# A change to a kernel

A Trainium2 kernel in raw Bass. Each change is traced through the code before it is run; then its result is given, and at the end why.

## The inputs

From the reference program:

~~~python
D_MODEL = 1024
BATCH = 1
SEQ = 256
DEPTH = 1
N_MIXERS = 2
RMS_EPS = 1e-6
GN_EPS = 1e-6
NEG_INF = -1e30
NSA_HEADS = 16
NSA_HEAD_DIM = 64
NSA_KV_GROUPS = 4
NSA_Q_PER_GROUP = NSA_HEADS // NSA_KV_GROUPS
NSA_WIDTH = NSA_HEADS * NSA_HEAD_DIM
NSA_KV_WIDTH = NSA_KV_GROUPS * NSA_HEAD_DIM
CMP_BLOCK = 32
CMP_STRIDE = 16
CMP_HIDDEN = 256
SLC_BLOCK = 64
SLC_TOPN = 16
SLC_Q_BLOCK = 32
WIN_SIZE = 512
WIN_Q_BLOCK = 128
FORCED_SCORE = 1e3
NSA_PROJ = NSA_WIDTH + 6 * NSA_KV_WIDTH + 3 * NSA_HEADS + 3 * NSA_WIDTH
REL_BUCKETS = 32
REL_MAX_DIST = 128
RET_HEADS = 4
RET_QK_DIM = 256
RET_V_DIM = 512
RET_QK_WIDTH = RET_HEADS * RET_QK_DIM
RET_WIDTH = RET_HEADS * RET_V_DIM
RET_CHUNK = 128
ROPE_BASE = 10000.0
RET_PROJ = 2 * RET_QK_WIDTH + 2 * RET_WIDTH
DEPTH_2 = 2
D_MIX = D_MODEL
SB_WIDTH = D_MIX // 2
CONV_WIDTH = D_MIX - SB_WIDTH
SB_HEAD_DIM = 64
SB_HEADS = SB_WIDTH // SB_HEAD_DIM
CONV_K = 3
Q_BLOCK = 128
D_FF = 7 * D_MODEL // 2
N_EXPERTS = 8
TOP_K = 2
def setup_inputs(seed=0):
    out = dict(first_inputs(seed))
    for name, value in second_inputs(seed + 1).items():
        if name != "x":
            out[name + "_2"] = value
    return out
def setup_inputs(seed=0):
    import zlib
    import numpy as np
    out = dict(_drawn_inputs(seed))
    spreads = {}
    factors = {'q_norm_g_2': 5.585,
     'k_norm_g_2': 4.736,
     'conv_b_2': 3.216,
     'attn_out_g_2': 2.892,
     'ple_norm_g_2': 81.075,
     'conv_out_g_2': 3.533,
     'ffn_norm_g_2': 4.069}
    for name, (base, spread) in spreads.items():
        noise = np.random.default_rng([zlib.crc32(name.encode()), seed]).standard_normal(out[name].shape)
        drawn = base * np.exp(spread * noise) if base else spread * noise
        out[name] = __import__('jax').numpy.asarray(drawn.astype(out[name].dtype))
    for name, factor in factors.items():
        out[name] = (out[name] * factor).astype(out[name].dtype)
    return out
~~~

## The kernel

This version passes the check below. Parts that the changes do not touch are left out, as marked.

~~~python
from contextlib import ExitStack
import numpy as np
import concourse.bass as bass
from concourse import mybir
F32 = mybir.dt.float32
F32R = mybir.dt.float32r
I32 = mybir.dt.int32
U32 = mybir.dt.uint32
ALU = mybir.AluOpType
ACT = mybir.ActivationFunctionType
AX = mybir.AxisListType.X
P = 128
S = 256
NT = S // P
D = 1024
KD = D // P
NB = 512
KU = 4
NH, DH, NG = 16, 64, 4
# ... lines 20 to 30 left out
NFB = FF // NB
NE = 8
EPS = 1e-6
RAW = 6
SPL = 3
AHEAD = SPL - 1
UNITS_ROUND = 2 * NFB * 2 + FF // (KU * P) * 2
# ... lines 38 to 50 left out
    def block(m, c0, n=NB, kt=KD):
        return [(m, k, min(KU, kt - k), c0, n) for k in range(0, kt, KU)]
# ... lines 53 to 76 left out
    before = nsa + mix(0) + ffn("dense_w1_2", "dense_w3_2", "dense_w2_2") + ple(0) + mix(1)
    return before, ffn("moe_w1_2", "moe_w3_2", "moe_w2_2"), ple(1)
def first_unit_of():
    at, out = 0, {}
# ... lines 81 to 87 left out
def build(nc, t, out):
    U = first_unit_of()
    B = {}
# ... lines 91 to 94 left out
        B[name] = nblk
# ... lines 96 to 107 left out
    before, per_round, after = weight_units()
    assert len(before) == U["ffn1"] and len(per_round) == UNITS_ROUND
    with ExitStack() as ctx:
        def sb(name, shape, dt=F32, scope=ctx):
            return scope.enter_context(nc.sbuf_tensor(name, shape, dt))
        def fill(name, used, scope=ctx):
            used = -(-used // 32) * 32
            if used % LINE:
                sb(name, [P, (LINE - used % LINE) // 4], scope=scope)
        fill("front", FRONT)
        raw = sb("raw", [P, RAW, KU * NB])
        whi = sb("whi", [P, SPL, KU * NB], F32R)
        wlo = sb("wlo", [P, SPL, KU * NB], F32R)
        h = sb("h", [P, NT, D])
        tok = sb("tok", [P, NT, D])
        xh = sb("xh", [P, KD, S], F32R)
        xl = sb("xl", [P, KD, S], F32R)
        con = sb("con", [P, SMALL_WORDS])
        fill("con_end", 4 * SMALL_WORDS)
# ... lines 127 to 133 stand in the diff
        ogain = part("ogain").rearrange("p (i k) -> p i k", k=KD)
# ... lines 135 to 145 stand in the diff
                XW = 2 * (CB // 2) * NG * NC_
                XT = XW + P - NG * NC_
                xw = sb("xw", [P, XT], scope=a)
            bias = sb("bias", [P, NH, S], scope=nsa)
# ... lines 150 to 202 left out
        with ExitStack() as ff:
# ... lines 204 to 206 left out
            with ExitStack() as a:
                hTh = sb("hTh", [P, FF // P, S], F32R, scope=a)
                hTl = sb("hTl", [P, FF // P, S], F32R, scope=a)
                zeros = sb("zeros", [P, D], scope=a)
# ... lines 211 to 227 stand in the diff
                ends = sb("ends", [P, 2, NT], scope=a)
                rowi = sb("rowi", [P, 2, NT], U32, scope=a)
# ... lines 230 to 235 stand in the diff
            with ExitStack() as a:
                ptTh = sb("ptTh", [P, 2, S], F32R, scope=a)
# ... lines 238 to 240 left out
        ps = ctx.enter_context(nc.psum_tensor("ps", [P, 8, NB], F32))
# ... lines 242 to 245 left out
        def sem(name, each_round=0):
            per[name] = each_round
            return ctx.enter_context(nc.semaphore(name))
        unit_loaded = [sem(f"unit_loaded{s}", 16 * UNITS_ROUND // RAW) for s in range(RAW)]
        high_done, low_done, half_used = (sem(n, 2 * UNITS_ROUND) for n in ("high_done", "low_done", "half_used"))
        banks_free = [sem(f"banks_free{i}", BLOCKS_ROUND // 2) for i in range(2)]
        hidden_turned, hidden_high, hidden_low = (
            sem(n, NFB) for n in ("hidden_turned", "hidden_high", "hidden_low"))
        act_step, dve_step = sem("act_step"), sem("dve_step")
        gate_made = sem("gate_made")
        hidden_made = sem("hidden_made")
        pick_done = sem("pick_done")
        zeros_set = sem("zeros_set")
        rows_cleared = sem("rows_cleared")
        rows_ready = sem("rows_ready")
# ... lines 261 to 263 left out
        last_stored = [sem(f"last_stored{half}") for half in range(2)]
# ... lines 265 to 273 stand in the diff
        h_turned = sem("h_turned")
# ... lines 275 to 295 left out
        logit_shift = sem("logit_shift")
        root_done = sem("root_done")
        factor_done = sem("factor_done")
# ... lines 299 to 303 left out
        xh_done = sem("xh_done")
# ... lines 305 to 328 left out
        ln_done = sem("ln_done")
# ... lines 330 to 337 stand in the diff
        slots_counted = sem("slots_counted")
        h_normed = sem("h_normed")
# ... lines 340 to 343 left out
        xl_done = sem("xl_done")
# ... lines 345 to 356 left out
        mix_squares = sem("mix_squares")
# ... lines 358 to 365 stand in the diff
            def at(self, semaphore, n):
                k = per[semaphore.name]
                return n if self.r is None or not k else self.r * k + n
# ... lines 369 to 371 left out
            def freed(self, b):
                count = len([x for x in range(b % 2, b + 1, 2) if x not in z_blocks])
                return self.at(banks_free[b % 2], count)
        def pair(b):
            return 2 * (b % 2)
        dense_diag, dense_cols = tok[:, 0, 0:S], tok[:, 0, S:2 * S]
        def turned_place(k, j):
            if k == 3:
                bank = 4 + j // KU + 2 * (j % KU // 2)
            else:
                bank = 4 + j // 2
# ... lines 383 to 388 stand in the diff
            return st[:, 8 + T:9 + T]
        def unit_columns(v, post):
            if (v >= U["ffn1"]) != post:
                return KU * NB if v >= U["o1"] else before[v][2] * before[v][4]
            _, _, nk, _, n = after[v - U["ffn1"]] if post else before[v]
# ... lines 394 to 398 left out
        def _(sp):
# ... lines 400 to 416 left out
            def store(half, n, semaphore):
                sp.wait_ge(y_copied, g.at(y_copied, 2))
                sp.dma_start(y_dram[half][bass.ds(n, 1)].rearrange("a p n -> p (a n)"),
                             yo[:, half * NB:(half + 1) * NB]).then_inc(semaphore, 16)
            def round_loads(r, e):
                g.r = r
                for j, unit in enumerate(per_round):
                    load(U["ffn1"] + j, unit, e)
                    if j == NFB:
                        for half in range(2):
# ... lines 427 to 433 stand in the diff
                round_loads(r, r)
            g.r = None
            sp.wait_ge(rounds_known, 1)
            rounds = sp.value_load(nround[0:1, 0:1], min_val=NE, max_val=2 * NE)
# ... lines 438 to 453 left out
        def _(pool):
# ... lines 455 to 469 left out
            for i in range(2):
                pool.wait_ge(mixl_done, 2 * i + 2)
                small(p_loaded, pt_in[:], t["pt"][i])
                if i == 0:
# ... lines 474 to 476 left out
                    pool.dma_start(tokens_dram.rearrange("a p d -> p a d"),
                                   zeros[:].unsqueeze(1).broadcast_to([P, 2 * NE + 1, D])).then_inc(rows_cleared, 16)
                    for half in range(2):
# ... lines 480 to 485 stand in the diff
                for k in range(2):
                    pool.indirect_dma_start(tokens_dram.rearrange("a p d -> (a p) d"),
                                            bass.IndirectOffsetOnAxis(ap=rowi[:, k, T:T + 1], axis=0),
                                            tok[:, T, :], None).then_inc(dispatched, 16)
# ... lines 490 to 498 left out
        def _(act):
            g = Prog()
            def step(ins):
                g.n += 1
                ins.then_inc(act_step, 1)
                act.wait_ge(act_step, g.n)
            AC = nc.scalar.activation
            def split_to(u):
                while g.split <= u:
                    v = g.split
                    n = unit_columns(v, g.post)
                    act.wait_ge(unit_loaded[v % RAW], g.at(unit_loaded[v % RAW], 16 * (v // RAW + 1)))
                    for half in range(2):
                        if v >= SPL:
                            last = half if unit_columns(v - SPL, g.post) == n else 1
                            act.wait_ge(half_used, g.at(half_used, 2 * (v - SPL) + last + 1))
                        c = slice(half * n // 2, (half + 1) * n // 2)
                        AC(whi[:, v % SPL, c], raw[:, v % RAW, c], ACT.Copy).then_inc(high_done, 1)
                    g.split += 1
            def root(k):
# ... lines 519 to 522 left out
                AC(st[:, 2:4], st[:, 0:2], ACT.Sqrt, scale=1.0 / D, bias=epst[:, 0:1])\
                    .then_inc(root_done, 1)
            def turned_high(k, half):
                act.wait_ge(h_turned, 2 * k + half - 1)
# ... lines 527 to 532 stand in the diff
                split_to(u + 1)
                turned_high(k, 1)
                root(k)
# ... lines 536 to 664 left out
                def turn(f):
                    act.wait_ge(hidden_turned, g.at(hidden_turned, f + 1))
                    AC(mTh[:, f * KU:(f + 1) * KU, :], ps[:, 6 + f % 2, :].rearrange("p (k n) -> p k n", k=KU),
                       ACT.Copy).then_inc(hidden_high, 1)
# ... lines 669 to 682 left out
            def mix(i):
# ... lines 684 to 737 left out
                for j in range(2):
                    ins = AC(xh[:, mix_tile(2 + j), :].rearrange("p (t n) -> p t n", t=NT), pv_place(j), ACT.Copy,
                             scale=ogain[:, i, 2 + j:3 + j])
# ... lines 741 to 746 left out
            def ple(i):
                ub, bb = U[f"ple{i}"], B[f"ple{i}"]
                start(3 * i + 3, ub)
                for j in range(2):
# ... lines 751 to 753 left out
                    if j == 0:
                        act.wait_ge(p_loaded, 16 * (i + 1))
                        AC(ptTh[:], pt_in[:], ACT.Copy).then_inc(ph_done, 1)
                split_to(ub + 5)
            act.wait_ge(con_loaded, 16)
            mix(0)
# ... lines 760 to 778 stand in the diff
            with act.Fori(0, rounds) as r:
                g.r = r
                expert(lambda: split_gathered(1))
                for half in range(2):
                    act.wait_ge(rows_stored[half], g.at(rows_stored[half], 16))
                for half in range(2):
                    act.wait_ge(half_used, g.at(half_used, 2 * (U["ffn1"] + UNITS_ROUND - 1 + half)))
                    AC(yo[:, half * NB:(half + 1) * NB], ps[:, 4 + half, :], ACT.Copy).then_inc(y_copied, 1)
# ... lines 787 to 792 left out
        def _(dve):
            g = Prog()
            def step(ins):
                g.n += 1
                ins.then_inc(dve_step, 1)
                dve.wait_ge(dve_step, g.n)
            V = nc.vector
            def split_to(u):
                while g.split <= u:
                    v = g.split
                    n = unit_columns(v, g.post)
                    for half in range(2):
                        dve.wait_ge(high_done, g.at(high_done, 2 * v + half + 1))
                        c = slice(half * n // 2, (half + 1) * n // 2)
                        V.tensor_tensor(wlo[:, v % SPL, c], raw[:, v % RAW, c], whi[:, v % SPL, c].bitcast(F32),
                                        ALU.subtract).then_inc(low_done, 1)
                    g.split += 1
            def invert_root(k):
# ... lines 811 to 822 stand in the diff
                    ins = V.scalar_tensor_tensor(out=xl[:, j, :], in0=xt[:, j, :], scalar=gains[:, 0, j:j + 1],
                                                 in1=xh[:, j, :].bitcast(F32), op0=ALU.mult, op1=ALU.subtract)
                ins.then_inc(xl_done, 1)
# ... lines 826 to 1038 left out
                def turn(f):
                    dve.wait_ge(hidden_high, g.at(hidden_high, NFB + f + 1))
                    k = slice(f * KU, (f + 1) * KU)
                    V.tensor_tensor(mTl[:, k, :], ps[:, 6 + f % 2, :].rearrange("p (k n) -> p k n", k=KU),
                                    mTh[:, k, :].bitcast(F32), ALU.subtract).then_inc(hidden_low, 1)
# ... lines 1044 to 1063 left out
            def mix(i):
# ... lines 1065 to 1146 left out
                def add_part(b):
                    j = (b - B[f"o{i}"]) % 2
                    dve.wait_ge(half_used, g.through(b))
                    for T in range(NT):
                        c = slice(j * NB, (j + 1) * NB)
# ... lines 1152 to 1157 stand in the diff
                dve.wait_ge(mix_sums, 2 * i + 1)
                V.tensor_copy(st[:, 24:26], ps[:, pair(B[f"o{i}"] + 1), 0:NT]).then_inc(conv_sums_copied, 1)
# ... lines 1160 to 1170 left out
                k, nu = 3 * i + 2, U[f"ffn{i}"]
                dve.wait_ge(mix_root, 2 * i + 2)
# ... lines 1173 to 1182 stand in the diff
                turned_low(3 * i + 3, 0)
                split_to(ub + 1)
                turned_low(3 * i + 3, 1)
# ... lines 1186 to 1189 left out
                V.tensor_tensor(ptTl[:], pt_in[:], ptTh[:].bitcast(F32), ALU.subtract).then_inc(pl_done, 1)
                for j in range(2):
                    split_to(min(ub + 2 * j + 1 + AHEAD, ub + 5))
                for j in range(2):
# ... lines 1194 to 1202 left out
                    dve.wait_ge(banks_free[b % 2], g.freed(b))
                    c = slice(j * NB, (j + 1) * NB)
                    V.tensor_tensor(h[:, :, c], h[:, :, c], pm[:], ALU.add).then_inc(h_half, 1)
                dve.wait_ge(h_half, 2 * i + 2)
            mix(0)
            split_to(U["ffn0"] + 2)
            invert_root(2)
# ... lines 1210 to 1304 stand in the diff
                expert(lambda: split_gathered(1))
            g.r = rounds
            for half in range(2):
                c = slice(half * NB, (half + 1) * NB)
# ... lines 1309 to 1321 left out
        def _(pe):
            g = Prog()
            mm = nc.tensor.matmul
            def turn(dst, src, idn=None):
                return nc.tensor.transpose(dst, src, ident if idn is None else idn)
# ... lines 1327 to 1348 left out
            def block(u, b, hi, lo, kt=KD, n=NB, nt=NT, units=None, norm=None, between=None):
                bank = pair(b)
                outs = [ps[:, bank + T, 0:n] for T in range(nt)]
                start_block(b)
                ku = units or KU
# ... lines 1354 to 1360 stand in the diff
                             (lambda: turn_rows(norm, 1)) if norm and i == 0 else None)
            def start_block(b):
                back = b - 2 if b - 2 not in z_blocks else B["z"] - (2 if (b - B["z"]) % 2 == 0 else 1)
                if back >= 0:
                    pe.wait_ge(banks_free[back % 2], g.freed(back))
# ... lines 1366 to 1371 left out
            def turn_rows(k, half):
                if k == 1:
# ... lines 1374 to 1389 stand in the diff
                .then_inc(tab_product, 1)
# ... lines 1391 to 1396 left out
            X = (tile_of(xh), tile_of(xl))
# ... lines 1398 to 1542 left out
            def unit_T(u, b, v, norm=None):
# ... lines 1544 to 1550 stand in the diff
                        turn_rows(norm, 1)
                    ks = range(half * KU // 2, (half + 1) * KU // 2)
                    pe.wait_ge(high_done, g.at(high_done, 2 * u + half + 1))
# ... lines 1554 to 1568 left out
            def dense():
                ub, bb = U["ffn0"], B["ffn0"]
# ... lines 1571 to 1586 left out
            def expert(x, hx, extra):
                ub, bb = U["ffn1"], B["ffn1"]
                def turn_hidden(f):
                    pe.wait_ge(banks_free[(bb + 2 * f + 1) % 2], g.freed(bb + 2 * f + 1))
                    if f >= 2:
                        pe.wait_ge(hidden_low, g.at(hidden_low, NFB + f - 1))
# ... lines 1593 to 1600 stand in the diff
                u, nk = ub + 4 * NFB, FF // P
                for k0 in range(0, nk, KU):
                    if k0 == 0:
                        pe.wait_ge(hidden_low, g.at(hidden_low, 2 * NFB - 1))
                        pe.wait_ge(y_copied, g.at(y_copied, 2))
# ... lines 1606 to 1614 left out
            def mix(i):
# ... lines 1616 to 1641 left out
                def stick(hb):
                    pe.wait_ge(sp_done, 2 * i + hb + 1)
                    for a in range(4):
                        for o, w_, x in (((0, S), ntri, (0, S)), ((S, S + P), ntri, (S, S + P)),
                                         ((P, S), nones, (S, S + P)), ):
                            mm(ps[:, 4 + a, o[0]:o[1]], w_, spb[:, a, x[0]:x[1]], start=False, stop=False,
                               skip_group_check=True)
                        for c in (0, S):
                            ins = mm(ps[:, 4 + a, c:c + P], ident, negm, start=False, stop=c == S,
                                     skip_group_check=True)
# ... lines 1652 to 1663 left out
                def sums(bank, j0):
                    for T in range(NT):
                        for j in range(j0, j0 + KU):
# ... lines 1667 to 1677 stand in the diff
                scores(0)
# ... lines 1679 to 1693 left out
                pe.wait_ge(mix_squares, 2 * i + 2)
# ... lines 1695 to 1702 stand in the diff
                    turn_rows(6, 0)
                block(ub, bb, *X, norm=3 * i + 3)
                block(ub + 2, bb + 1, *X)
                pe.wait_ge(pl_done, i + 1)
                for j in range(2):
                    block(ub + 4 + j, bb + 2 + j, tile_of(ptTh), tile_of(ptTl), kt=2)
            mix(0)
# ... lines 1710 to 1750 stand in the diff
            M = (lambda k, T: mTh[:, k, :], lambda k, T: mTl[:, k, :])
            with pe.Fori(0, rounds) as r:
                g.r = r
                pe.wait_ge(gather_low, g.at(gather_low, 1))
# ... lines 1755 to 1767 left out
def square_constants():
# ... lines 1769 to 1775 stand in the diff
    square = np.concatenate([np.asarray(x, np.float32) for x in parts], axis=1)
    return square, np.asarray(tril, np.float32), np.asarray(diag, np.float32)
# ... lines 1778 to 1793 left out
    before, per_round, after = weight_units()
# ... lines 1795 to 1811 left out
    square, tril, diag = square_constants()
# ... lines 1813 to 1831 left out
    return np.ascontiguousarray(np.concatenate(list(parts.values()), axis=1), np.float32)
# ... lines 1833 to 1864 left out
~~~

## The check

Each version is built for the chip and then run in the instruction-level simulator with its race detector on. The run must end, and the outputs must be finite and agree with the reference within bounds. A version can fail by a data race, a semaphore race, a deadlock, NaN or inf, wrong values, a read of memory that it has not written, or a refusal by the build. The simulator fills memory that was never written with NaN and refuses most reads of bytes that still belong to an earlier tile. The race detector takes semaphore waits and drains, with what follows from them, as order. Queue order serves between TensorE's matmuls and transposes, except in the row-tile case below; on another engine it does not order a compute instruction's write after an earlier compute instruction's read, whatever the distance. It also counts as data races, when nothing orders them, two engines on one PSUM bank and 32-partition quadrant, reads included; two matmuls from different row tiles of one tiling mode into one bank and quadrant; and two Pool instructions in which different Q7 cores both read or both write the same 16 partitions, the cores being counted from each operand's start partition. A wait on an engine's compute instruction covers its earlier compute instructions. Most reads of SBUF or PSUM bytes last written under another tensor's name are refused, padding included.

## Change 1, to the kernel above

~~~diff
--- before.py
+++ after.py
@@ -127,7 +127,7 @@
         def part(name):
             a, n = SMALL[name]
             return con[:, a:a + n]
-        ident, ntri, nones, negm, stri, ones, iota = (part("square")[:, i * P:(i + 1) * P] for i in range(7))
+        ident, ntri, nones, negm, stri, ones, place_ = (part("square")[:, i * P:(i + 1) * P] for i in range(7))
         keep = stri
         tril8, bdiag = part("tril"), part("diag")
         gains = part("gains").rearrange("p (i k) -> p i k", k=KD)
@@ -135,11 +135,10 @@
         qkg = part("qkg").rearrange("p (i j) -> p i j", j=2)
         convw = part("convw").rearrange("p (i k j) -> p i k j", i=2, j=4)
         rw = part("rw").rearrange("p (k e) -> p k e", e=NE)
-        rws = sb("rws", [P, KD, 2, NE], F32R)
         st = sb("st", [P, 64])
         epst = sb("epst", [P, 1])
         nround = sb("nround", [1, 1], I32)
-        fill("common_end", 512 + 256 + 32 + 32)
+        fill("common_end", 256 + 32 + 32)
         with ExitStack() as nsa:
             with ExitStack() as a:
                 kc2 = sb("kc2", [P, NT, 2 * NG, 2, DH], scope=a)
@@ -211,17 +210,17 @@
             with ExitStack() as a:
                 mTh = sb("mTh", [P, FF // P, P], F32R, scope=a)
                 mTl = sb("mTl", [P, FF // P, P], F32R, scope=a)
-                xnh = sb("xnh", [P, NT, D], F32R, scope=a)
-                xnl = sb("xnl", [P, NT, D], F32R, scope=a)
+                router_x = sb("router_x", [P, KD, S], scope=a)
                 xgh = sb("xgh", [P, KD, P], F32R, scope=a)
                 xgl = sb("xgl", [P, KD, P], F32R, scope=a)
                 yo = sb("yo", [P, D], scope=a)
                 xin = sb("xin", [P, D], scope=a)
-                pick = sb("pick", [P, NT, P], F32R, scope=a)
+                pick = sb("pick", [P, NT, P], scope=a)
                 lg = sb("lg", [P, NT, NE], scope=a)
                 cmpa = sb("cmpa", [P, NT, NE, NE], scope=a)
                 cmpb = sb("cmpb", [P, NT, NE, NE], scope=a)
-                sel = sb("sel", [P, NT, NE], scope=a)
+                rank = sb("rank", [P, NT, NE], scope=a)
+                sel = sb("sel", [P, NT, NE], F32R, scope=a)
                 gw = sb("gw", [P, NT, NE], scope=a)
                 slot = sb("slot", [P, NT, NE], scope=a)
                 rowf = sb("rowf", [P, 2, NT, NE], scope=a)
@@ -230,6 +229,7 @@
                 rowy = sb("rowy", [P, 2, NT], U32, scope=a)
                 gk = sb("gk", [P, 2, NT], scope=a)
                 cnt = sb("cnt", [P, NE + 4], scope=a)
+                order = sb("order", [P, 2, P], F32R, scope=a)
             with ExitStack() as a:
                 sb("hidden_words", [P, 2 * FF], scope=a)
                 yg = sb("yg", [P, 2, NT, D], scope=a)
@@ -265,9 +265,9 @@
         y_copied = sem("y_copied", 2)
         y_fetched = [sem(f"y_fetched{half}") for half in range(2)]
         h_combined = sem("h_combined")
-        gathered = sem("gathered", 1)
-        gather_high = sem("gather_high", 1)
-        gather_low = sem("gather_low", 1)
+        gathered = sem("gathered", 2)
+        gather_high = sem("gather_high", 2)
+        gather_low = sem("gather_low", 2)
         rounds_known = sem("rounds_known")
         h_half = sem("h_half")
         stored = sem("stored")
@@ -330,8 +330,12 @@
         mix_root = sem("mix_root")
         mixh_done = sem("mixh_done")
         ph_done = sem("ph_done")
-        router_high = sem("router_high")
-        xn_high = sem("xn_high")
+        order_set = sem("order_set")
+        router_x_act = sem("router_x_act")
+        router_x_dve = sem("router_x_dve")
+        router_squares = sem("router_squares")
+        router_mean = sem("router_mean")
+        h_row = sem("h_row")
         router_logits = sem("router_logits")
         sel_done = sem("sel_done")
         gate_exp = sem("gate_exp")
@@ -358,8 +362,6 @@
         mixl_done = sem("mixl_done")
         p_loaded = sem("p_loaded")
         pl_done = sem("pl_done")
-        router_low = sem("router_low")
-        xn_low = sem("xn_low")
         class Prog:
             def __init__(self):
                 self.r, self.n, self.split, self.post = None, 0, 0, False
@@ -383,6 +385,10 @@
             return ps[:, bank, (j % 2) * S:(j % 2 + 1) * S]
         def pv_place(j):
             return ps[:, 4 + 2 * j:6 + 2 * j, 3 * P:4 * P]
+        def nth(k):
+            return k - (k > 5)
+        def gathered_place(j):
+            return ps[:, 6 + j // KU, (j % KU) * P:(j % KU + 1) * P]
         def mix_tile(j):
             return (j + KU) % KD
         def factor(T):
@@ -427,7 +433,7 @@
                             store(half, r, rows_stored[half])
                     if j == 2 * NFB:
                         sp.wait_ge(dispatched, 64)
-                        sp.wait_ge(gathered, g.at(gathered, 1))
+                        sp.wait_ge(gathered, g.at(gathered, 2))
                         sp.dma_start(xin[:], tokens_dram[bass.ds(r + 1, 1)].rearrange("a p d -> p (a d)"))\
                             .then_inc(xin_loaded, 16)
             with sp.Fori(0, NE) as r:
@@ -480,6 +486,8 @@
                         pool.dma_start(y_dram[half][NE + 1:2 * NE + 1].rearrange("a p n -> p a n"),
                                        zeros[:, 0:NB].unsqueeze(1).broadcast_to([P, NE, NB]))\
                             .then_inc(rows_cleared, 16)
+            pool.wait_ge(router_logits, 1)
+            pool.memset(yo[:], 0.0).then_inc(y_copied, 2)
             pool.wait_ge(rows_cleared, 48)
             pool.wait_ge(rows_ready, 1)
             for T in range(NT):
@@ -527,6 +535,36 @@
                 for j in range(half * KU, (half + 1) * KU):
                     ins = AC(xh[:, j, :], turned_place(k, j), ACT.Copy, scale=gains[:, k, j:j + 1])
                 ins.then_inc(xh_done, 1)
+            def start_router(u):
+                AC(order[:], part("square")[:, 4 * P:6 * P].rearrange("p (a n) -> p a n", a=2), ACT.Copy)\
+                    .then_inc(order_set, 1)
+                split_to(u + 1)
+                for half in range(2):
+                    b = B["o1"] + 2 + half
+                    c = slice(half * NB, (half + 1) * NB)
+                    for T in range(NT):
+                        if half and T == 0:
+                            act.wait_ge(h_row, 1)
+                        else:
+                            act.wait_ge(banks_free[b % 2], g.freed(b))
+                        o = 32 + 2 * half + T
+                        ins = AC(tok[:, T, c], h[:, T, c], ACT.Square, accum_out=st[:, o:o + 1])
+                    if half == 0:
+                        ins.then_inc(router_squares, 1)
+                    act.wait_ge(h_turned, 10 + half - 1)
+                    for j in range(half * KU, half * KU + 2):
+                        ins = AC(router_x[:, j, :], turned_place(5, j), ACT.Copy, scale=gains[:, 5, j:j + 1])
+                    ins.then_inc(router_x_act, 1)
+                act.wait_ge(router_x_act, 2)
+                act.wait_ge(router_mean, 1)
+                for T in range(NT):
+                    ins = AC(st[:, 2 + T:3 + T], st[:, 34 + T:35 + T], ACT.Sqrt, scale=1.0 / D,
+                             bias=st[:, 36 + T:37 + T])
+                ins.then_inc(root_done, 1)
+                act.wait_ge(factor_done, 6)
+                for T in range(NT):
+                    ins = AC(tok[:, T, :], h[:, T, :], ACT.Copy, scale=factor(T))
+                ins.then_inc(h_normed, 1)
             def start(k, u):
                 split_to(u)
                 turned_high(k, 0)
@@ -760,19 +798,18 @@
             start(2, U["ffn0"])
             dense()
             ple(0)
-            AC(rws[:, :, 0, :], rw[:], ACT.Copy).then_inc(router_high, 1)
             mix(1)
-            start(5, U["ffn1"])
-            act.wait_ge(h_normed, 1)
-            AC(xnh[:], tok[:], ACT.Copy).then_inc(xn_high, 1)
+            start_router(U["ffn1"])
             act.wait_ge(logit_shift, 1)
-            AC(gw[:], gw[:], ACT.Exp).then_inc(gate_exp, 1)
+            for T in range(NT):
+                ins = AC(gw[:, T], gw[:, T], ACT.Exp, scale=factor(T))
+            ins.then_inc(gate_exp, 1)
             def split_gathered(n):
-                act.wait_ge(gathered, g.at(gathered, n + 1))
-                for j in range(KD):
-                    ins = AC(xgh[:, j, :], ps[:, 6 + j // 4, (j % 4) * P:(j % 4 + 1) * P], ACT.Copy,
-                             scale=gains[:, 5, j:j + 1])
-                ins.then_inc(gather_high, 1)
+                for half in range(2):
+                    act.wait_ge(gathered, g.at(gathered, 2 * n + half + 1))
+                    for j in range(half * KU, (half + 1) * KU):
+                        ins = AC(xgh[:, j, :], gathered_place(j), ACT.Copy, scale=gains[:, 5, j:j + 1])
+                    ins.then_inc(gather_high, 1)
             split_gathered(0)
             act.wait_ge(rounds_known, 1)
             rounds = act.value_load(nround[0:1, 0:1], min_val=NE, max_val=2 * NE)
@@ -811,12 +848,17 @@
                 dve.wait_ge(root_done, k + 1)
                 V.reciprocal(st[:, 8:10], st[:, 2:4]).then_inc(factor_done, 1)
             def turned_low(k, half):
-                dve.wait_ge(xh_done, 2 * k + half + 1)
+                dve.wait_ge(xh_done, 2 * nth(k) + half + 1)
                 for j in range(half * KU, (half + 1) * KU):
                     ins = V.scalar_tensor_tensor(out=xl[:, j, :], in0=turned_place(k, j),
                                                  scalar=gains[:, k, j:j + 1], in1=xh[:, j, :].bitcast(F32),
                                                  op0=ALU.mult, op1=ALU.subtract)
                 ins.then_inc(xl_done, 1)
+            def router_columns(half):
+                dve.wait_ge(h_turned, 10 + half - 1)
+                for j in range(half * KU + 2, (half + 1) * KU):
+                    ins = V.tensor_scalar(router_x[:, j, :], turned_place(5, j), gains[:, 5, j:j + 1], None, ALU.mult)
+                ins.then_inc(router_x_dve, 1)
             for half in range(2):
                 dve.wait_ge(xh_done, half + 1)
                 for j in range(half * KU, (half + 1) * KU):
@@ -1152,6 +1194,8 @@
                         ins = V.scalar_tensor_tensor(out=h[:, T, c], in0=ps[:, pair(b) + T, :],
                                                      scalar=st[:, 28 + T:29 + T], in1=h[:, T, c], op0=ALU.mult,
                                                      op1=ALU.add)
+                        if T == 0 and b == B["o1"] + 3:
+                            ins.then_inc(h_row, 1)
                     ins.then_inc(banks_free[b % 2], 1)
                 dve.wait_ge(conv_high, i + 1)
                 low_part(KU, 2 * KU, mixed, conv_low)
@@ -1173,10 +1217,21 @@
                 dve.wait_ge(banks_free[(B[f"o{i}"]) % 2], g.freed(B[f"o{i}"]))
                 dve.wait_ge(banks_free[(B[f"o{i}"] + 1) % 2], g.freed(B[f"o{i}"] + 1))
                 step(V.reciprocal(st[:, 28:30], st[:, 26:28]))
-                for j in range(2):
-                    add_part(B[f"o{i}"] + 2 + j)
-                    split_to(nu + j)
-                    turned_low(k, j)
+                if i == 0:
+                    for j in range(2):
+                        add_part(B["o0"] + 2 + j)
+                        split_to(nu + j)
+                        turned_low(k, j)
+                else:
+                    split_to(nu)
+                    add_part(B["o1"] + 2)
+                    split_to(nu + 1)
+                    router_columns(0)
+                    dve.wait_ge(router_squares, 1)
+                    V.tensor_scalar(st[:, 36:38], st[:, 32:34], 1.0 / D, EPS, ALU.mult, ALU.add)\
+                        .then_inc(router_mean, 1)
+                    add_part(B["o1"] + 3)
+                    router_columns(1)
             def ple(i):
                 ub, bb = U[f"ple{i}"], B[f"ple{i}"]
                 split_to(ub)
@@ -1210,95 +1265,79 @@
             spread_factor(2, dense_diag)
             dense()
             ple(0)
-            dve.wait_ge(router_high, 1)
-            V.tensor_tensor(rws[:, :, 1, :], rw[:], rws[:, :, 0, :].bitcast(F32), ALU.subtract)\
-                .then_inc(router_low, 1)
             mix(1)
             invert_root(5)
-            dve.wait_ge(factor_done, 6)
-            for T in range(NT):
-                ins = V.tensor_scalar(tok[:, T, :], h[:, T, :], factor(T), None, ALU.mult)
-            ins.then_inc(h_normed, 1)
             dve.wait_ge(router_logits, 1)
-            for T in range(NT):
-                ins = V.tensor_scalar(lg[:, T], ps[:, 0, 2 * T * NE:(2 * T + 1) * NE], factor(T), None, ALU.mult)
-            step(ins)
-            for T in range(NT):
-                ins = V.scalar_tensor_tensor(out=lg[:, T], in0=ps[:, 0, (2 * T + 1) * NE:(2 * T + 2) * NE],
-                                             scalar=factor(T), in1=lg[:, T], op0=ALU.mult, op1=ALU.add)
-            step(ins)
+            step(V.tensor_copy(lg[:].rearrange("p t e -> p (t e)"), ps[:, 4, 0:NT * NE]))
             other = lg[:].unsqueeze(2).broadcast_to([P, NT, NE, NE])
             own = lg[:].unsqueeze(3).broadcast_to([P, NT, NE, NE])
-            for T in range(NT):
-                V.tensor_tensor(cmpa[:, T], other[:, T], own[:, T], ALU.is_gt)
-                ins = V.tensor_tensor(cmpb[:, T], other[:, T], own[:, T], ALU.is_equal)
-            step(ins)
-            for T in range(NT):
-                ins = V.tensor_tensor(cmpb[:, T], cmpb[:, T], tril8.rearrange("p (a b) -> p a b", a=NE), ALU.mult)
-            step(ins)
+            lower = tril8.rearrange("p (a b) -> p a b", a=NE).unsqueeze(1).broadcast_to([P, NT, NE, NE])
+            V.tensor_tensor(cmpa[:], other, own, ALU.is_gt)
+            step(V.tensor_tensor(cmpb[:], other, own, ALU.is_equal))
+            step(V.tensor_tensor(cmpb[:], cmpb[:], lower, ALU.mult))
             step(V.tensor_tensor(cmpa[:], cmpa[:], cmpb[:], ALU.add))
-            step(V.tensor_reduce(sel[:].rearrange("p t e -> p (t e)"),
+            step(V.tensor_reduce(rank[:].rearrange("p t e -> p (t e)"),
                                    cmpa[:].rearrange("p t a b -> p (t a) b"), AX, ALU.add))
-            V.tensor_scalar(sel[:], sel[:], 2.0, None, ALU.is_lt).then_inc(sel_done, 1)
+            V.tensor_scalar(sel[:], rank[:], 2.0, None, ALU.is_lt).then_inc(sel_done, 1)
+            chosen = sel[:].bitcast(F32)
+            step(V.tensor_reduce(st[:, 12:14], lg[:], AX, ALU.max))
+            V.tensor_tensor(gw[:], lg[:], st[:, 12:14].unsqueeze(2).broadcast_to([P, NT, NE]), ALU.subtract)\
+                .then_inc(logit_shift, 1)
             dve.wait_ge(sel_done, 1)
-            step(V.tensor_reduce(st[:, 12:14], lg[:], AX, ALU.max))
-            for T in range(NT):
-                ins = V.tensor_scalar(gw[:, T], lg[:, T], st[:, 12 + T:13 + T], None, ALU.subtract)
-            ins.then_inc(logit_shift, 1)
-            dve.wait_ge(xn_high, 1)
-            V.tensor_tensor(xnl[:], tok[:], xnh[:].bitcast(F32), ALU.subtract).then_inc(xn_low, 1)
             dve.wait_ge(slots_counted, 1)
-            V.tensor_scalar(slot[:], ps[:, 1, 0:NT * NE].rearrange("p (t e) -> p t e", t=NT), 1.0, None, ALU.add)
-            step(V.tensor_reduce(cnt[:, NE:NE + 1], ps[:, 1, NT * NE:NT * NE + NE], AX, ALU.max))
-            step(V.tensor_tensor(slot[:], slot[:], sel[:], ALU.mult))
-            step(V.tensor_scalar(slot[:], slot[:], 1.0, None, ALU.subtract))
-            step(V.tensor_scalar(cnt[:, NE + 1:NE + 2], cnt[:, NE:NE + 1], float(P), float(NE), ALU.is_gt, ALU.mult))
-            step(V.tensor_scalar(cnt[:, NE + 2:NE + 3], cnt[:, NE + 1:NE + 2], float(NE), None, ALU.add))
-            V.tensor_copy(nround[:], cnt[0:1, NE + 2:NE + 3]).then_inc(rounds_known, 1)
+            step(V.scalar_tensor_tensor(out=slot[:], in0=ps[:, 1, 0:NT * NE].rearrange("p (t e) -> p t e", t=NT),
+                                        scalar=1.0, in1=chosen, op0=ALU.add, op1=ALU.mult))
             def make_pick():
                 for T in range(NT):
-                    ins = V.tensor_scalar(pick[:, T, :], iota, slot[:, T, 0:1], None, ALU.is_equal)
+                    ins = V.tensor_scalar(pick[:, T, :], place_, slot[:, T, 0:1], None, ALU.is_equal)
                 ins.then_inc(pick_done, 1)
+            def count_rounds():
+                dve.wait_ge(slots_counted, 2)
+                step(V.tensor_reduce(cnt[:, NE:NE + 1], ps[:, 0, 0:NE], AX, ALU.max))
+                step(V.tensor_scalar(cnt[:, NE + 1:NE + 2], cnt[:, NE:NE + 1], float(P), float(NE), ALU.is_gt,
+                                     ALU.mult))
+                step(V.tensor_scalar(cnt[:, NE + 2:NE + 3], cnt[:, NE + 1:NE + 2], float(NE), None, ALU.add))
+                V.tensor_copy(nround[:], cnt[0:1, NE + 2:NE + 3]).then_inc(rounds_known, 1)
             def make_rows():
                 low, high = rowf[:, 0], rowf[:, 1]
-                step(V.tensor_scalar(low, slot[:], float(P), float((NE - 1) * P), ALU.is_ge, ALU.mult))
+                step(V.tensor_scalar(low, slot[:], float(P + 1), float((NE - 1) * P), ALU.is_ge, ALU.mult))
                 step(V.tensor_tensor(low, low, slot[:], ALU.add))
-                step(V.scalar_tensor_tensor(out=low, in0=iota[:, 0:NE].unsqueeze(1).broadcast_to([P, NT, NE]),
+                step(V.scalar_tensor_tensor(out=low, in0=place_[:, 0:NE].unsqueeze(1).broadcast_to([P, NT, NE]),
                                             scalar=float(P), in1=low, op0=ALU.mult, op1=ALU.add))
-                V.scalar_tensor_tensor(out=high, in0=low, scalar=1.0, in1=sel[:], op0=ALU.add, op1=ALU.mult)
-                step(V.scalar_tensor_tensor(out=low, in0=low, scalar=float(2 * NE * P), in1=sel[:], op0=ALU.subtract,
-                                            op1=ALU.mult))
+                V.tensor_tensor(high, low, chosen, ALU.mult)
+                step(V.scalar_tensor_tensor(out=low, in0=low, scalar=float((2 * NE + 1) * P + 1), in1=chosen,
+                                            op0=ALU.subtract, op1=ALU.mult))
                 V.tensor_reduce(ends[:, 0], low, AX, ALU.min)
                 step(V.tensor_reduce(ends[:, 1], high, AX, ALU.max))
                 V.tensor_tensor(low, low, ends[:, 0].unsqueeze(2).broadcast_to([P, NT, NE]), ALU.is_equal)
                 step(V.tensor_tensor(high, high, ends[:, 1].unsqueeze(2).broadcast_to([P, NT, NE]), ALU.is_equal))
                 V.tensor_scalar(rowi[:, 0], ends[:, 0], float(2 * NE * P), None, ALU.add)
-                V.tensor_scalar(rowi[:, 1], ends[:, 1], 1.0, None, ALU.subtract)
+                V.tensor_scalar(rowi[:, 1], ends[:, 1], float(P + 1), None, ALU.subtract)
                 V.tensor_scalar(rowy[:, 0], ends[:, 0], float((2 * NE + 1) * P), None, ALU.add)
-                V.tensor_scalar(rowy[:, 1], ends[:, 1], float(P - 1), None, ALU.add).then_inc(rows_ready, 1)
+                V.tensor_scalar(rowy[:, 1], ends[:, 1], 1.0, None, ALU.subtract).then_inc(rows_ready, 1)
                 step(V.tensor_tensor(rowf[:], rowf[:], gw[:].unsqueeze(1).broadcast_to([P, 2, NT, NE]), ALU.mult))
                 V.tensor_reduce(gk[:].rearrange("p k t -> p (k t)"), rowf[:].rearrange("p k t e -> p (k t) e"), AX,
                                 ALU.add)
             def split_gathered(n):
-                dve.wait_ge(gather_high, g.at(gather_high, n + 1))
-                for j in range(KD):
-                    ins = V.scalar_tensor_tensor(
-                        out=xgl[:, j, :], in0=ps[:, 6 + j // 4, (j % 4) * P:(j % 4 + 1) * P],
-                        scalar=gains[:, 5, j:j + 1], in1=xgh[:, j, :].bitcast(F32), op0=ALU.mult,
-                        op1=ALU.subtract)
-                ins.then_inc(gather_low, 1)
-            dve.wait_ge(rounds_known, 1)
+                for half in range(2):
+                    dve.wait_ge(gather_high, g.at(gather_high, 2 * n + half + 1))
+                    for j in range(half * KU, (half + 1) * KU):
+                        ins = V.scalar_tensor_tensor(
+                            out=xgl[:, j, :], in0=gathered_place(j), scalar=gains[:, 5, j:j + 1],
+                            in1=xgh[:, j, :].bitcast(F32), op0=ALU.mult, op1=ALU.subtract)
+                    ins.then_inc(gather_low, 1)
             make_pick()
+            count_rounds()
             dve.wait_ge(gate_exp, 1)
-            step(V.tensor_tensor(gw[:], gw[:], sel[:], ALU.mult))
+            step(V.tensor_tensor(gw[:], gw[:], chosen, ALU.mult))
             step(V.tensor_reduce(st[:, 14:16], gw[:], AX, ALU.add))
             step(V.reciprocal(st[:, 16:18], st[:, 14:16]))
             for T in range(NT):
                 ins = V.tensor_scalar(gw[:, T], gw[:, T], st[:, 16 + T:17 + T], None, ALU.mult)
             step(ins)
-            V.memset(yo[:], 0.0).then_inc(y_copied, 2)
+            make_rows()
             split_gathered(0)
-            make_rows()
+            dve.wait_ge(rounds_known, 1)
             rounds = dve.value_load(nround[0:1, 0:1], min_val=NE, max_val=2 * NE)
             with dve.Fori(0, rounds) as r:
                 g.r = r
@@ -1354,7 +1393,7 @@
                 nu = -(-kt // ku)
                 for i in range(nu):
                     if norm is not None:
-                        pe.wait_ge(xl_done, 2 * norm + i + 1)
+                        pe.wait_ge(xl_done, 2 * nth(norm) + i + 1)
                     if i and between:
                         between()
                     products(u + i, min(ku, kt - i * ku), n, hi, lo, i * ku, outs, i == 0, i == nu - 1,
@@ -1374,16 +1413,25 @@
                     pe.wait_ge(h_ready, half + 1)
                 elif k in (2, 5):
                     b = B[f"o{k // 3}"] + 2 + half
-                    pe.wait_ge(banks_free[b % 2], g.freed(b))
+                    if (k, half) == (5, 1):
+                        pe.wait_ge(h_row, 1)
+                    else:
+                        pe.wait_ge(banks_free[b % 2], g.freed(b))
                 elif k == 3:
                     pe.wait_ge(h_ready, 2 + half + 1)
                 elif k == 4:
                     pe.wait_ge(h_half, half + 1)
                 elif k == 6:
                     pe.wait_ge(h_combined, half + 1)
-                for j in range(half * KU, (half + 1) * KU):
-                    for T in range(NT):
-                        ins = turn(turned_place(k, j)[:, T * P:(T + 1) * P], h[:, T, j * P:(j + 1) * P])
+                js = range(half * KU, (half + 1) * KU)
+                if (k, half) == (5, 1):
+                    pairs = [(j, T) for T in range(NT) for j in js]
+                else:
+                    pairs = [(j, T) for j in js for T in range(NT)]
+                for j, T in pairs:
+                    if (k, half, j, T) == (5, 1, KU, 1):
+                        pe.wait_ge(banks_free[b % 2], g.freed(b))
+                    ins = turn(turned_place(k, j)[:, T * P:(T + 1) * P], h[:, T, j * P:(j + 1) * P])
                 ins.then_inc(h_turned, 1)
             pe.wait_ge(oh_loaded, 16)
             mm(ps[0:NH, 4, 0:LREV], tabx[:], oh[:, 512:512 + LREV], start=True, stop=True)\
@@ -1544,7 +1592,7 @@
                 if v == 0:
                     start_block(b)
                 if norm is not None:
-                    pe.wait_ge(xl_done, 2 * norm + v + 1)
+                    pe.wait_ge(xl_done, 2 * nth(norm) + v + 1)
                 wh, wl = split_view(u, KU, NB)
                 for half in range(2):
                     if norm is not None and v == 0 and half:
@@ -1593,8 +1641,10 @@
                     for k in range(KU):
                         ins = turn(ps[:, 6 + f % 2, k * P:(k + 1) * P], ht[:, 0, k * P:(k + 1) * P])
                     ins.then_inc(hidden_turned, 1)
+                def second_half():
+                    pe.wait_ge(gather_low, g.at(gather_low, 2))
                 for f in range(NFB):
-                    block(ub + 4 * f, bb + 2 * f, *x, nt=1)
+                    block(ub + 4 * f, bb + 2 * f, *x, nt=1, between=second_half if f == 0 else None)
                     if f:
                         turn_hidden(f - 1)
                     block(ub + 4 * f + 2, bb + 2 * f + 1, *x, nt=1)
@@ -1667,11 +1717,11 @@
                             ins = mm(ps[:, bank, T:T + 1], mixs[:, j, T * P:(T + 1) * P], ones[:, 0:1],
                                      start=j == j0, stop=j == j0 + KU - 1)
                     ins.then_inc(mix_sums, 1)
-                def project(j):
+                def project(j, middle=None):
                     b = B[f"o{i}"] + j
                     start_block(b)
                     products(U[f"o{i}"] + j, KU, NB, *X, 0 if j < 2 else KU,
-                             [ps[:, pair(b) + T, :] for T in range(NT)], True, True)
+                             [ps[:, pair(b) + T, :] for T in range(NT)], True, True, middle)
                 unit_T(iu + 6, ib + 3, 0)
                 unit_T(iu + 7, ib + 3, 1)
                 pe.wait_ge(qkT_done, i + 1)
@@ -1695,8 +1745,11 @@
                 pe.wait_ge(mixl_done, 2 * i + 2)
                 sums(7, 0)
                 project(2)
-                turn_rows(3 * i + 2, 0)
-                project(3)
+                if i == 0:
+                    turn_rows(2, 0)
+                    project(3)
+                else:
+                    project(3, lambda: turn_rows(5, 0))
             def ple(i):
                 ub, bb = U[f"ple{i}"], B[f"ple{i}"]
                 if i:
@@ -1710,41 +1763,46 @@
             dense()
             ple(0)
             mix(1)
-            turn_rows(5, 1)
-            pe.wait_ge(router_low, 1)
+            def keep_busy(n):
+                for _ in range(n):
+                    mm(ps[:, 5, :], order[:, 1, :], whi[:, U["ffn1"] % SPL, 0:NB], start=True, stop=True)
+            pe.wait_ge(order_set, 1)
+            for half in range(2):
+                if half:
+                    turn_rows(5, 1)
+                pe.wait_ge(router_x_act, half + 1)
+                pe.wait_ge(router_x_dve, half + 1)
+                for k in range(half * KU, (half + 1) * KU):
+                    for T in range(NT):
+                        ins = mm(ps[:, 4, T * NE:(T + 1) * NE], router_x[:, k, T * P:(T + 1) * P], rw[:, k, :],
+                                 start=k == 0 and T == 0, stop=k == KD - 1, skip_group_check=True)
+            ins.then_inc(router_logits, 1)
+            pe.wait_ge(high_done, 2 * U["ffn1"] + 2)
+            keep_busy(6)
             pe.wait_ge(banks_free[(B["o1"] + 2) % 2], g.freed(B["o1"] + 2))
             pe.wait_ge(banks_free[(B["o1"] + 3) % 2], g.freed(B["o1"] + 3))
-            for half in range(2):
-                pe.wait_ge(xl_done, 11 + half)
-                for k in range(half * KU, (half + 1) * KU):
-                    for T in range(NT):
-                        a, b = xh[:, k, T * P:(T + 1) * P], xl[:, k, T * P:(T + 1) * P]
-                        mm(ps[:, 0, 2 * T * NE:(2 * T + 2) * NE], a, rws[:, k].rearrange("p a e -> p (a e)"),
-                           start=k == 0 and T == 0, stop=False, skip_group_check=True)
-                        ins = mm(ps[:, 0, 2 * T * NE:(2 * T + 1) * NE], b, rws[:, k, 0, :], start=False,
-                                 stop=k == KD - 1, skip_group_check=True)
-            ins.then_inc(router_logits, 1)
             pe.wait_ge(sel_done, 1)
-            mm(ps[:, 1, 0:NE], stri, sel[:, 0, :], start=True, stop=True)
-            mm(ps[:, 1, NE:2 * NE], stri, sel[:, 1, :], start=True, stop=False)
-            mm(ps[:, 1, NE:2 * NE], ones, sel[:, 0, :], start=False, stop=True)
-            mm(ps[:, 1, 2 * NE:3 * NE], ones, sel[:, 0, :], start=True, stop=False)
-            mm(ps[:, 1, 2 * NE:3 * NE], ones, sel[:, 1, :], start=False, stop=True).then_inc(slots_counted, 1)
-            def gathered_place(j):
-                return ps[:, 6 + j // 4, (j % 4) * P:(j % 4 + 1) * P]
+            mm(ps[:, 1, 0:NE], order[:, 0, :], sel[:, 0, :], start=True, stop=True)
+            mm(ps[:, 1, NE:2 * NE], order[:, 0, :], sel[:, 1, :], start=True, stop=False)
+            mm(ps[:, 1, NE:2 * NE], order[:, 1, :], sel[:, 0, :], start=False, stop=True).then_inc(slots_counted, 1)
+            mm(ps[:, 0, 0:NE], order[:, 1, :], sel[:, 0, :], start=True, stop=False)
+            mm(ps[:, 0, 0:NE], order[:, 1, :], sel[:, 1, :], start=False, stop=True).then_inc(slots_counted, 1)
+            keep_busy(3)
             def turn_tokens():
                 pe.wait_ge(xin_loaded, g.at(xin_loaded, 16))
                 pe.wait_ge(hidden_low, g.at(hidden_low, 2 * NFB))
-                for j in range(KD):
-                    ins = turn(gathered_place(j), xin[:, j * P:(j + 1) * P])
+                for half in range(2):
+                    for j in range(half * KU, (half + 1) * KU):
+                        ins = turn(gathered_place(j), xin[:, j * P:(j + 1) * P])
+                    ins.then_inc(gathered, 1)
+            pe.wait_ge(pick_done, 1)
+            pe.wait_ge(h_normed, 1)
+            for half in range(2):
+                for j in range(half * KU, (half + 1) * KU):
+                    for T in range(NT):
+                        ins = mm(gathered_place(j), tok[:, T, j * P:(j + 1) * P], pick[:, T, :], start=T == 0,
+                                 stop=T == 1)
                 ins.then_inc(gathered, 1)
-            pe.wait_ge(pick_done, 1)
-            pe.wait_ge(xn_low, 1)
-            for j in range(KD):
-                for T in range(NT):
-                    mm(gathered_place(j), xnh[:, T, j * P:(j + 1) * P], pick[:, T, :], start=T == 0, stop=False)
-                    ins = mm(gathered_place(j), xnl[:, T, j * P:(j + 1) * P], pick[:, T, :], start=False, stop=T == 1)
-            ins.then_inc(gathered, 1)
             pe.wait_ge(rounds_known, 1)
             rounds = pe.value_load(nround[0:1, 0:1], min_val=NE, max_val=2 * NE)
             G = (lambda k, T: xgh[:, k, :], lambda k, T: xgl[:, k, :])
@@ -1769,7 +1827,7 @@
     i = np.arange(P)
     r, c = i[:, None], i[None, :]
     parts = [r == c, -1.0 * (r >= c), -np.ones((P, P)), np.where(r >= c, -1e30, 0.0), r < c,
-             np.ones((P, P)), np.broadcast_to(c, (P, P))]
+             np.ones((P, P)), np.broadcast_to(c + 1, (P, P))]
     e = np.arange(NE)
     tril = np.broadcast_to((e[None, :] < e[:, None]).reshape(1, 64), (P, 64))
     diag = (r // NC_ == e[None, :]) & (r < 8 * NC_)
~~~

### Trace

1. The hunks, in order.
- `iota` becomes `place_`, with values c+1 (last hunk).
- `rws`, `xnh`, `xnl` go. `router_x`, `rank` and `order` (F32R) are added; `pick` becomes F32, `sel` F32R; `common_end` drops 512.
- `gathered`, `gather_high`, `gather_low` count 2 a round; SP waits for 2. Six semaphores are new, four removed.
- `nth(k)` renumbers `xh_done` and `xl_done`; `gathered_place` moves up.
- Pool takes over the `yo` memset.
- ACT `start_router`: squares of `h`, two `router_x` columns per half, root, `tok`. Exp gains `scale=factor(T)`; `split_gathered` runs in halves.
- DVE `router_columns`, `h_row`, a reordered tail of `mix(1)`, rewritten routing arithmetic, `count_rounds`.
- PE: `turn_rows(5, 1)` in T order, `turn_rows(5, 0)` inside `project(3)`, logits in bank 4, `keep_busy` in bank 5, counts in banks 1 and 0, gather in halves.

2. Where do the turned columns of norm 5 lie? For k other than 3, `bank = 4 + j // 2`, all 128 partitions. So j = 0, 1 are in bank 4, j = 2, 3 in bank 5, j = 4, 5 in bank 6 and j = 6, 7 in bank 7.
ACT reads `range(half * KU, half * KU + 2)`: bank 4, then bank 6. DVE reads `range(half * KU + 2, (half + 1) * KU)`: bank 5, then bank 7. Do the two engines share a bank? They do not, in either half.
`h_turned` is waited as `2 * k + half - 1`, which gives 9 and 10 for k = 5, the values of `10 + half - 1`.

3. Do the logit matmuls into `ps[:, 4, T * NE:(T + 1) * NE]` meet ACT's read of bank 4? In half 0 PE first waits `router_x_act` ≥ 1, raised by the last of ACT's two copies out of bank 4. `start=k == 0 and T == 0` clears the bank's written-bits once. T = 1, k = 0 finds clear bits in columns 8 to 15 and overwrites. In half 1 the transposes of `turn_rows(5, 1)` write banks 6 and 7, leaving bank 4's bits alone. The accumulation is sound.

4. `keep_busy(6)` writes bank 5. DVE's read of bank 5 is covered by `router_x_dve` ≥ 1, waited earlier on PE. DVE reads bank 4 for `lg` meanwhile, a different bank. `whi` slot `U["ffn1"] % SPL` is covered by `high_done` ≥ `2 * U["ffn1"] + 2`, both halves of that unit, and `order` by `order_set`.

5. Two `then_inc` on one instruction? `h_row` rides on T = 0 and `banks_free` on T = 1, so they are separate instructions. DVE writes `h[:, 0, 512:1024]`, and PE and ACT wait `h_row` before reading it. For T = 1, PE waits `g.freed(b)` at `(5, 1, KU, 1)`. With the pairs ordered T first, (4, 1) is the first T = 1 pair. ACT waits `freed(b)` for T = 1 as well. Every read of `h` follows its write.

6. ACT's writes to `tok`: the Square results fill `tok[:, T, c]`, then the Copy overwrites all of `tok`. Between them stand `act.wait_ge(router_x_act, 2)`, a wait on a later ACT instruction that covers the squares, and `factor_done` ≥ 6. The same wait covers the read of `st[:, 34:36]`. `st[:, 36:38]` is mean of the first half plus EPS, under `router_mean`, so the root is sqrt(s1/D + s0/D + EPS). That matches the norm.

7. `nth`: with norm 5 no longer raising `xh_done` or `xl_done`, k = 6 maps to 5 and waits for 11 and 12. Those are the values that norm 6 now produces, after the 10 of norms 0 to 4. `root_done` and `factor_done` still reach 6 at norm 5.

8. Counts. `slots_counted` = 1 follows the three matmuls into bank 1, which DVE then reads. The next two matmuls write bank 0, read after `slots_counted` ≥ 2. The banks are distinct. `chosen` is read after `dve.wait_ge(sel_done, 1)`.

9. Row arithmetic. `slot` is now old slot + 1 for chosen experts and 0 otherwise; `place_` = c + 1 keeps `pick` equal. New `low` = old low + 1 + P. Subtracting `(2 * NE + 1) * P + 1` gives old low − 2·NE·P, as before. `high` = old low + P + 1, so `rowi[:, 1]` = old low and `rowy[:, 1]` = old low + P, the former 1 + (P − 1). The indices agree.

10. The first gather on PE. After `pick_done` and `h_normed`, half 0 (j = 0 to 3) writes bank 6 and raises `gathered` to 1; half 1 writes bank 7 and raises it to 2. ACT reads bank 6 at `gathered` ≥ 1 while PE writes bank 7. DVE reads bank 6 at `gather_high` ≥ 1 while ACT reads bank 7, then bank 7 at ≥ 2. No two engines share a bank there. Earlier readers of banks 6 and 7 are covered by `router_x_act` and `router_x_dve` ≥ 2.

11. Round counts. In round r, `split_gathered(1)` waits 2r + 3 and 2r + 4; the prologue leaves 2 and each round adds 2. For r = 0 that is 3 and 4, for r = 7 it is 17 and 18. PE waits `gather_low` ≥ 2r + 1 before the round and 2r + 2 in `second_half`, before unit i = 1, which reads k = 4 to 7. SP waits 2r + 2 before reloading `xin`: round r − 1's transposes are complete. `turn_hidden(0)` writes bank 6 after `second_half`, so after both DVE halves.

12. Does ACT's rewrite of `xgh` in round r follow PE's and DVE's reads? `turn_tokens` comes after `hidden_low` ≥ 2·NFB on PE, which follows all matmuls on `xgh`, and ACT waits `gathered`. The order holds through that chain.

13. The Pool memset of `yo`. It follows `router_logits`, which follows `router_x_dve` ≥ 2 and `router_x_act` ≥ 2, so all of `mix(1)`'s work on those engines. SP's `store` waits `y_copied` ≥ 2. Pool's neighbours are DMAs that do not touch `yo`. `zeros`, whose scope shares this region, is read by DMAs issued at i == 0; its bytes start after `hTh` and `hTl`, 2 × 28 × 256 × 4 = 57,344 bytes in.

14. Aliasing of the new tensors against `zeros`. The old scope began `mTh`, `mTl` (28,672 bytes), then `xnh`, `xnl`, `xgh`, `xgl` (24,576), `yo` to 57,344, then `xin` over `zeros`. The new offsets: `router_x` 28,672 to 36,864, `xgh`, `xgl` to 45,056, `yo` to 49,152, `xin` to 53,248, `pick` to 54,272. Then `lg` 64, `cmpa` and `cmpb` 512 each, four of 64, `rowf` 128, four of 16 padded to at most 32, `cnt` 64: at most 55,936. `order` adds 1,024, ending by 56,960, under 57,344. No new write lands on `zeros`.

15. `order` and `router_x` overlay `hTl` and other scopes inside `ff`. `hTl` was last read in `dense()`, long before. The tensors of `mix` and `ple` are declared in lines left out, so their overlap with `order`, written at the top of `start_router` without a wait, cannot be formed.

16. Operand types. The logit and gather matmuls pair F32 with F32; the count matmuls and `keep_busy` pair F32R with F32R, written as F32R by ACT and DVE. The Trainium skill, page "PSUM — Partial Sum Buffer", limits a VectorE instruction to one PSUM tensor input; the new `slot` instruction has one, `chosen` being in SBUF.

17. The Exp on ACT reads `factor(T)` after `factor_done` ≥ 6 and `gw` after `logit_shift`. Scaling by a positive factor keeps the ranks and gives the same softmax. `value_load` on DVE now follows `rounds_known`. In `make_rows`, `low` is overwritten next to the read for `high` in the same pattern as before, on an in-place instruction pair with a `step` following.

18. Step 17 needs a closer look: `V.tensor_tensor(high, low, chosen, ...)` reads `low`, and the next instruction writes `low` with no wait between. The passing kernel has this same adjacent pair on the same bytes, and the check accepted that exact access order; the diff alters only constants there.

19. Weighing. The printed lines show no certain fault. The riskiest new access is the logit accumulation into bank 4 beside ACT's read, closed by `pe.wait_ge(router_x_act, half + 1)`. The remaining exposure is a race through aliased scopes that are left out. The forecast is a pass.

Verdict before the run: it passes the check (chance of passing: 62 in 100).

### Result

The version passed the check. It also gave the right result on a Trainium2 chip.

## Why change 1 passed

A near version failed with a data race:

~~~text
PsumBankConflict: PSUM bank conflict (core 0): DVE READ(ps) and the earlier PE WRITE(ps) both use PSUM bank 1, partitions 0-31, and nothing orders them: the earlier instruction is PE instruction #4359 and engine DVE is only synchronized with PE instructions through #4357.
Prior Instruction I-9449 :  PE Matmult out=[dt.float32@ps_set+528:[[4096, 128], [1, 8]]] in=[dt.float32r@sel_set+8:[[16, 128], [1, 8]], dt.float32r@order_set+128:[[256, 128], [1, 128]]] start_tensor_calc=False stop_tensor_calc=True tile_size=(128, 128) tile_position=(0, 0)  update:S[slots_counted]++1
[cut]
~~~

From that version to this one:

~~~diff
--- before.py
+++ after.py
@@ -1294,5 +1294,5 @@
             def count_rounds():
                 dve.wait_ge(slots_counted, 2)
-                step(V.tensor_reduce(cnt[:, NE:NE + 1], ps[:, 1, NT * NE:NT * NE + NE], AX, ALU.max))
+                step(V.tensor_reduce(cnt[:, NE:NE + 1], ps[:, 0, 0:NE], AX, ALU.max))
                 step(V.tensor_scalar(cnt[:, NE + 1:NE + 2], cnt[:, NE:NE + 1], float(P), float(NE), ALU.is_gt,
                                      ALU.mult))
@@ -1786,6 +1786,6 @@
             mm(ps[:, 1, NE:2 * NE], order[:, 0, :], sel[:, 1, :], start=True, stop=False)
             mm(ps[:, 1, NE:2 * NE], order[:, 1, :], sel[:, 0, :], start=False, stop=True).then_inc(slots_counted, 1)
-            mm(ps[:, 1, 2 * NE:3 * NE], order[:, 1, :], sel[:, 0, :], start=True, stop=False)
-            mm(ps[:, 1, 2 * NE:3 * NE], order[:, 1, :], sel[:, 1, :], start=False, stop=True).then_inc(slots_counted, 1)
+            mm(ps[:, 0, 0:NE], order[:, 1, :], sel[:, 0, :], start=True, stop=False)
+            mm(ps[:, 0, 0:NE], order[:, 1, :], sel[:, 1, :], start=False, stop=True).then_inc(slots_counted, 1)
             keep_busy(3)
             def turn_tokens():
~~~

The easiest place to break is the split of the count matmuls. The change raises `slots_counted` twice. After the first increment DVE reads `ps[:, 1, 0:NT * NE]` for `slot`, while PE goes straight on to the two matmuls that form the totals.

In the near version those two wrote `ps[:, 1, 2 * NE:3 * NE]`, in the same bank. The message's prior instruction is the last of them: output offset 528 = 512 + 16, 8 columns, `sel` at offset 8, `order` at offset 128, raising `slots_counted`. DVE is synchronized only through #4357, two instructions before #4359, which fits `dve.wait_ge(slots_counted, 1)`. The DVE read is cut from the message; in the printed code the `slot` instruction is the only DVE read of bank 1 between the wait for 1 and the wait for 2.

The rule comes from the message and from the Trainium skill, page "PSUM — Partial Sum Buffer": two engines on one bank and quadrant collide even at disjoint columns, so this could harm a chip run where the two accesses overlap in time (not run). The kernel before the change also kept the totals in bank 1, protected by a single increment on the fifth matmul.

Here the totals go to `ps[:, 0, 0:NE]`. Bank 0 is free after the two `banks_free` waits, and DVE reads it only after `dve.wait_ge(slots_counted, 2)`.

The trace in hindsight. Step 8 decided it: totals in bank 0, slots in bank 1. Step 18 is false in one clause: the diff alters more than constants there, since the `scalar_tensor_tensor` that wrote `high` becomes a `tensor_tensor` and `sel[:]` becomes `chosen`; the read of `low` followed by its write is unchanged. Step 6 misnames `st[:, 36:38]`: it is the first half's sum divided by D, not that half's mean, although the step's formula for the root is right. Step 2 inferred the `h_turned` values 9 and 10 from a printed formula; step 7 relied on counts from left-out lines. Step 14 assumed that the expert scope starts where `hTh` does and guessed the padding. Step 15 left the overlap of `order` with the `mix` and `ple` tensors open; the pass shows no race there. Step 18 closed on precedent without naming an order for the write to `low` after its read; the pass shows the detector accepts that pair. Step 19 ranked bank 4 as riskiest, whereas the near version broke at the counts.

To carry over. When one semaphore increment after a group of matmuls is split so that another engine can read early, check which PSUM bank the remaining matmuls write. Unless those matmuls are ordered after the read or write another quadrant, it must differ from the bank being read, because disjoint columns of one bank and quadrant still collide.
